# A change to a kernel

A Trainium2 kernel in Tile. Each change is traced through the code before it is run; then its result is given, and at the end why.

## The inputs

From the reference program:

~~~python
D_MODEL = 1024
BATCH = 1
SEQ = 512
DEPTH = 2
N_A_LAYERS = DEPTH // 2
N_B_LAYERS = DEPTH - N_A_LAYERS
EXPAND = 2
D_A = EXPAND * D_MODEL
POOL_WINDOWS = (2, 4, 8, 16)
N_POOL_GROUPS = len(POOL_WINDOWS)
POOL_GW = D_A // N_POOL_GROUPS
ATTN_PAIRS = ((128, 1), (512, 4), (2048, 16))
N_GROUPS = len(ATTN_PAIRS)
N_HEADS = 16
HEAD_DIM = D_MODEL // N_HEADS
D_B = N_HEADS * HEAD_DIM
BLK = 128
DN_ALPHA = (2 * DEPTH) ** 0.25
DN_BETA = (8 * DEPTH) ** -0.25
LN_EPS = 1e-5
NEG_INF = -1e30
DEPTH_2 = 1
MIX_W = 1024
CONV_K = 3
CONV_GROUPS = 8
HEAD_DIM_2 = 64
N_KV = 4
HPG = N_HEADS // N_KV
KV_W = N_KV * HEAD_DIM_2
L_CMP = 32
STRIDE_CMP = 16
CMP_HIDDEN = 128
L_SEL = 64
N_SEL_BLOCKS = 16
WINDOW = 512
Q_BLOCK = 16
CHUNK = 128
GM_GROUPS = 8
GM_GW = MIX_W // GM_GROUPS
N_BRANCH = 3
EPS = 1e-6
NEG = -1e30
A_OFF = 0
A_COLS = 4 * MIX_W
B_OFF = A_OFF + A_COLS
B_COLS = 2 * MIX_W + 6 * KV_W + 3 * N_HEADS
C_OFF = B_OFF + B_COLS
C_COLS = 3 * MIX_W
G_OFF = C_OFF + C_COLS
def setup_inputs(seed=0):
    out = dict(first_inputs(seed))
    for name, value in second_inputs(seed + 1).items():
        if name != "x":
            out[name + "_2"] = value
    for name, value in third_inputs(seed + 2).items():
        if name != "x":
            out[name + "_3"] = value
    return out
def setup_inputs(seed=0):
    import zlib
    import numpy as np
    out = dict(_drawn_inputs(seed))
    spreads = {}
    factors = {'norm2_w_3': 3.184}
    for name, (base, spread) in spreads.items():
        noise = np.random.default_rng([zlib.crc32(name.encode()), seed]).standard_normal(out[name].shape)
        drawn = base * np.exp(spread * noise) if base else spread * noise
        out[name] = __import__('jax').numpy.asarray(drawn.astype(out[name].dtype))
    for name, factor in factors.items():
        out[name] = (out[name] * factor).astype(out[name].dtype)
    return out
~~~

## The kernel

This version passes the check below. Parts that the changes do not touch are left out, as marked.

~~~python
import math
from contextlib import ExitStack
import numpy as np
import concourse.bass as bass
import concourse.tile as tile
from concourse import mybir
F32 = mybir.dt.float32
F32R = mybir.dt.float32r
I32 = mybir.dt.int32
U8 = mybir.dt.uint8
AF = mybir.ActivationFunctionType
ALU = mybir.AluOpType
AX = mybir.AxisListType
PSUM = bass.MemoryType.PSUM
P = 128
S = 512
D = 1024
NT = S // P
KT = D // P
ALPHA = 4.0 ** 0.25
LN_EPS = 1e-5
EPS = 1e-6
NEG = -1e30
POOL_W = (2, 4, 8, 16)
SLOPES_1 = [[2.0 ** (-8.0 * (g * 16 + h + 1) / 48) for h in range(16)] for g in range(3)]
# ... lines 26 to 34 left out
class K:
    def __init__(self, ctx, tc, I):
        self.tc, self.nc, self.I = tc, tc.nc, I
        self.tasks, self.cols = [], {}
        ep = ctx.enter_context
        self.const = ep(tc.tile_pool(name="const", bufs=1))
        self.wp = ep(tc.tile_pool(name="wp", bufs=3))
        self.big = ep(tc.tile_pool(name="big", bufs=6))
        self.wk = ep(tc.tile_pool(name="wk", bufs=2))
        self.sm = ep(tc.tile_pool(name="sm", bufs=3))
        self.mmp = ep(tc.tile_pool(name="mmp", bufs=3, space=PSUM))
        self.sp = ep(tc.tile_pool(name="sp", bufs=2, space=PSUM))
        self.tp = ep(tc.tile_pool(name="tp", bufs=2, space=PSUM))
        self.op = ep(tc.tile_pool(name="op", bufs=1, space=PSUM))
        self.dr = ep(tc.tile_pool(name="dr", bufs=1, space=bass.MemoryType.DRAM))
    def b16(self, dt=F32, shape=(P, KT, S), name="b"):
        return self.big.tile(list(shape), dt, name=name, tag="b16")
    def f(self, name, shape=(P, S), dt=F32):
        return self.wk.tile(list(shape), dt, name=name, tag="f", bufs=8)
    def qt(self, name, shape=(P, S), dt=F32):
        return self.wk.tile(list(shape), dt, name=name, tag="q", bufs=2)
    def a(self, name, shape=(P, S), dt=F32):
        return self.wk.tile(list(shape), dt, name=name, tag="a", bufs=6)
    def x4(self, name, shape=(P, D), dt=F32):
        return self.wk.tile(list(shape), dt, name=name, tag="x4", bufs=6)
    def small(self, shape, tag="sm", dt=F32, bufs=None):
        return self.sm.tile(list(shape), dt, name=tag, tag=tag, bufs=bufs)
    def mm(self, shape=(P, S), name="mm"):
        return self.mmp.tile(list(shape), F32, name=name, tag="mm")
    def ps_s(self, shape=(P, S)):
        return self.sp.tile(list(shape), F32, name="S", tag="S")
    def ps_t(self, shape=(P, NT, P)):
        return self.tp.tile(list(shape), F32, name="T", tag="T")
    def ps_o(self, shape=(P, S)):
        return self.op.tile(list(shape), F32, name="O", tag="O")
    def col(self, name, shape):
        t = self.const.tile(list(shape), F32, name=name)
# ... lines 72 to 78 stand in the diff
        t = self.x4("row", (P, n))
        self.nc.sync.dma_start(out=t, in_=bass.AP(tensor=ap.tensor, offset=ap.offset, ap=[[0, P], [1, n]]))
        return t
    def wraw(self, src, kt, n):
        r = self.wp.tile([P, kt, n], F32, name="wr", tag="wr", bufs=3)
        self.nc.sync.dma_start(out=r, in_=src)
        return r
    def w(self, src, kt, n=P):
        with self.tc.high_priority():
            r = self.wraw(src, kt, n)
            h = self.wp.tile([P, kt, n], F32R, name="wh", tag="wh")
            l = self.wp.tile([P, kt, n], F32R, name="wl", tag="wl")
            self.nc.scalar.activation(h, r, AF.Copy)
            self.nc.vector.tensor_sub(l, r, h.bitcast(F32))
        return h, l
    def split(self, hi, lo, src):
        self.nc.scalar.activation(hi, src, AF.Copy)
        self.nc.vector.tensor_sub(lo, src, hi.bitcast(F32))
    def prod_a(self, ps, w, x, kt, first=True, last=True, tok=slice(0, S), k0=0):
        mm = self.nc.tensor.matmul
        (wh, wl), (xh, xl) = w, x
        for k in range(kt):
            mm(ps, lhsT=wh[:, k], rhs=xh[:, k0 + k, tok], start=first and k == 0, stop=False)
            mm(ps, lhsT=wh[:, k], rhs=xl[:, k0 + k, tok], start=False, stop=False)
            mm(ps, lhsT=wl[:, k], rhs=xh[:, k0 + k, tok], start=False, stop=last and k == kt - 1)
    def form_a(self, src, x, kt=KT, tok=slice(0, S), n=P):
        w = self.w(src, kt, n)
        ps = self.mm((n, tok.stop - tok.start))
        self.prod_a(ps, w, x, kt, tok=tok)
        return ps
    def prod_b(self, ps, ws, x, sel, kts, k0=0, first=True, last=True):
# ... lines 110 to 127 left out
    def form_b(self, src, x, evac, sels, kts=(4, 4), k0w=0, k0x=0, pair=True):
        ws = self.w_b(src, k0w, kts)
        n = len(sels)
        i = 0
        while i < n:
            c = 2 if pair and i + 1 < n else 1
            ps = self.mm((P, c, 256))
            for j in range(c):
                self.prod_b(ps[:, j], ws, x, sels[i + j], kts, k0=k0x)
            evac(i, c, ps)
            i += c
    def rsqrt(self, v, n, mult, eps):
        nc = self.nc
        x = self.small((P, n), "rs_x")
        nc.vector.tensor_scalar(x, v, mult, eps, op0=ALU.mult, op1=ALU.add)
        y = self.small((P, n), "rs_y")
        s = self.small((P, n), "rs_s", I32)
        nc.vector.tensor_scalar(s, x.bitcast(I32), 1, None, op0=ALU.logical_shift_right)
        nc.vector.tensor_scalar(y.bitcast(I32), s, -1.0, float(0x5F3759DF), op0=ALU.mult, op1=ALU.add)
        a = self.small((P, n), "rs_a")
        for _ in range(3):
            nc.vector.tensor_mul(a, y, y)
            nc.vector.tensor_mul(a, a, x)
            nc.vector.tensor_scalar(a, a, -0.5, 1.5, op0=ALU.mult, op1=ALU.add)
            nc.vector.tensor_mul(y, y, a)
        return y
    def mean_rstd(self, halves, eps):
# ... lines 155 to 158 left out
        mv = self.small((P, 2), "mv")
        nc.vector.bn_aggr(mv, st)
        return mv[:, 0:1], self.rsqrt(mv[:, 1:2], 1, 1.0, eps)
    def bcast_tok(self, src, n=NT):
# ... lines 163 to 166 left out
    def ln_stats(self, st, j, y):
        t = self.ps_t()
        for n in range(NT):
            self.nc.tensor.transpose(t[:, n], y[:, n * P:(n + 1) * P], self.ident)
        for n in range(NT):
            self.nc.vector.bn_stats(st[:, n, j], t[:, n])
    def ln_end(self, st, eps):
        mv = self.small((P, NT, 2), "mv4", bufs=1)
        for n in range(NT):
            self.nc.vector.bn_aggr(mv[:, n], st[:, n])
        m = self.bcast_tok(mv[:, :, 0])
        return m, self.bcast_tok(self.rsqrt(mv[:, :, 1], NT, 1.0, eps))
    def rms_add(self, ps, j, x, kt=KT):
# ... lines 180 to 182 left out
        self.nc.tensor.matmul(ps, lhsT=self.ones, rhs=sq, start=j == 0, stop=j == kt - 1)
    def rms_end(self, ps, n=NT):
# ... lines 185 to 190 left out
    def modulate(self, j, x, r, A, B, dst):
        t = self.f("md")
        self.nc.vector.tensor_mul(t, x, r)
        self.nc.scalar.activation(t, t, AF.Identity, scale=A[:, j:j + 1], bias=B[:, j:j + 1])
        self.split(dst[0][:, j], dst[1][:, j], t)
# ... lines 196 to 226 left out
    def bg(self, n):
        for _ in range(n):
            if self.tasks:
                self.tasks.pop(0)()
# ... lines 231 to 235 left out
        self.ident = self.col("ident", (P, P))
# ... lines 237 to 242 left out
def block1(k, xT):
    nc, I = k.nc, k.I
    acc = k.b16(name="xT")
# ... lines 246 to 255 left out
    for half in range(2):
        z = None
        for g in (2 * half, 2 * half + 1):
# ... lines 259 to 280 left out
            for m in range(4):
                ps = k.form_a(I["w_in_a"][16 + 4 * g + m], x)
                sg = k.f("sg")
                nc.scalar.activation(sg, ps, AF.Silu)
                ps = k.form_a(I["w_grp_a"][g, m], (pg[:, 0], pg[:, 1]), kt=4)
                t = k.f("zt")
                nc.vector.scalar_tensor_tensor(t, ps, scale_a[:, 4 * g + m:4 * g + m + 1], sg, op0=ALU.mult, op1=ALU.mult)
                kk = 4 * (g % 2) + m
                k.split(z[0][:, kk], z[1][:, kk], t)
                k.bg(1)
        for j in range(8):
            ps = k.form_a(I["w_out_a"][j, :, 8 * half:8 * half + 8], z)
            a = acc[:, j]
            if half == 0:
                nc.vector.scalar_tensor_tensor(a, a, ALPHA, ps, op0=ALU.mult, op1=ALU.add)
            else:
                nc.vector.tensor_add(a, a, ps)
                k.ln_stats(st, j, a)
            k.bg(1)
    h1 = k.b16(F32R, name="h1h"), k.b16(F32R, name="h1l")
    mean, rstd = k.ln_end(st, LN_EPS)
    for j in range(8):
        a = acc[:, j]
        ln_apply(k, 0, j, a, mean, rstd)
        k.split(h1[0][:, j], h1[1][:, j], a)
    return acc, h1
def ln_apply(k, l, j, a, mean, rstd):
    nc = k.nc
# ... lines 309 to 315 stand in the diff
        nc.scalar.dma_start(out=accd[:, 4 * q:4 * q + 4], in_=acc[:, 4 * q:4 * q + 4])
    ctx = ctx_steps(k)
# ... lines 318 to 325 stand in the diff
    M, L = (mgt[:, 11], mgt[:, 12]), (mgt[:, 13], mgt[:, 14])
    nat = [lambda t, kk, n=n: t[:, kk, n * P:(n + 1) * P] for n in range(NT)]
    perm = [lambda t, kk, n=n: t[:, kk, n:S:NT] for n in range(NT)]
    V = [None] * 3
    for j in range(8):
        if j % 2 == 0:
            for g in range(3):
                V[g] = k.x4(f"v{g}", (P, NT, 256))
                k.form_b(I["w_v"][4 * g + j // 2], h1,
                         lambda i, c, ps, g=g: nc.scalar.activation(V[g][:, i:i + c], ps, AF.Copy),
                         nat if g == 0 else perm)
        q, kk = [None] * 3, [None] * 3
        for g in range(3):
            for nm, dst, src in (("q", q, I["w_in_b"]), ("k", kk, I["w_k"])):
                ps = k.form_a(src[8 * g + j], h1)
                t = k.f("qk")
                o, i_ = (t, ps) if g == 0 else (t.rearrange("p (r i) -> p r i", r=NT), ps.rearrange("p (i r) -> p r i", r=NT))
                if nm == "q":
                    nc.scalar.activation(o, i_, AF.Copy, scale=0.125)
# ... lines 345 to 361 stand in the diff
                    pe = k.a("pe", (P, 2, 256))
                    blocks = []
                    for a in range(2):
                        n = 2 * n2 + a
                        qa = (q[0] if g == 0 else q[1])[r, n * P:(n + 1) * P]
                        c0 = 0
# ... lines 368 to 380 stand in the diff
                    tps = k.ps_t()
                    for a, b in blocks:
                        nc.tensor.transpose(tps[:, 2 * a + b], pe[:, a, b * P:(b + 1) * P], k.ident)
                    pt = k.a("pt", (P, NT, P))
                    b0 = 2 * blocks[0][0] + blocks[0][1]
                    if n2:
                        nc.scalar.activation(pt[:, b0:], tps[:, b0:], AF.Copy)
                    else:
# ... lines 389 to 403 stand in the diff
    sgt = k.b16(name="sgt")
    for j in range(8):
        ps = k.form_a(I["w_in_b"][24 + j], h1)
        nc.scalar.activation(sgt[:, j], ps, AF.Silu)
    acc = k.b16(name="acc1")
    for q in range(2):
        nc.sync.dma_start(out=acc[:, 4 * q:4 * q + 4], in_=accd[:, 4 * q:4 * q + 4])
    stp = mgt[:, 0:2].rearrange("p a b c -> p (a b c)").rearrange("p (a b) -> p a b", a=NT)
    nc.vector.tensor_copy(stp[:, :, :16], M[1])
    nc.vector.tensor_copy(stp[:, :, 16:], L[1])
    def permute(src, n, to_nat, tag):
        tps = k.ps_t((n, NT, P))
        for r in range(NT):
            nc.tensor.transpose(tps[:, r], src[:, r], k.ident)
        row = k.f("prow", (n, S))
        if to_nat:
            nc.vector.tensor_copy(row.rearrange("p (i r) -> p r i", r=NT), tps)
        else:
            nc.vector.tensor_copy(row.rearrange("p (r i) -> p r i", r=NT), tps.rearrange("p a b -> p (a b)").rearrange("p (i r) -> p r i", r=NT))
        tp2 = k.ps_t((P, NT, n))
        for r in range(NT):
            nc.tensor.transpose(tp2[:, r], row[:, r * P:(r + 1) * P], k.ident[:n, :n])
# ... lines 426 to 450 left out
    mg = k.b16(F32R, name="mgh"), k.b16(F32R, name="mgl")
    for j in range(8):
        t0, t1 = k.ps_t(), k.ps_t()
        for n in range(NT):
            nc.tensor.transpose(t0[:, n], O0[:, n, 2 * j:2 * j + 2].rearrange("p a b -> p (a b)"), k.ident)
        c = k.f("mc")
        nc.scalar.activation(c, t0.rearrange("p a b -> p (a b)"), AF.Copy)
        for n in range(NT):
            nc.tensor.transpose(t1[:, n], O1[:, n, 2 * j:2 * j + 2].rearrange("p a b -> p (a b)"), k.ident)
# ... lines 460 to 462 left out
        k.split(mg[0][:, j], mg[1][:, j], c)
    st = k.small((P, NT, 8, 6), "bst", bufs=1)
    for j in range(8):
        ps = k.form_a(I["w_out_b"][j], mg)
        a = acc[:, j]
        nc.vector.scalar_tensor_tensor(a, a, ALPHA, ps, op0=ALU.mult, op1=ALU.add)
        k.ln_stats(st, j, a)
    mean, rstd = k.ln_end(st, LN_EPS)
    ss = k.mm((1, S))
    for j in range(8):
        ln_apply(k, 1, j, acc[:, j], mean, rstd)
        nc.sync.dma_start(out=x2d[:, j], in_=acc[:, j])
        k.rms_add(ss, j, acc[:, j])
# ... lines 476 to 482 stand in the diff
    for j in js:
        th = k.f("th")
        nc.scalar.activation(th, k.form_a(I["w_g2"][8 * i + j], hT), AF.Tanh, scale=0.5)
        ps = k.form_a(I["w_br"][i, j], y)
        if i == 0:
            nc.vector.scalar_tensor_tensor(mT[:, j], th, 1.0, ps, op0=ALU.add, op1=ALU.mult)
        else:
            nc.vector.scalar_tensor_tensor(th, th, 1.0, ps, op0=ALU.add, op1=ALU.mult)
            nc.gpsimd.tensor_add(mT[:, j], mT[:, j], th)
def branch_a(k, hT):
    nc, I = k.nc, k.I
    cw, cb = k.col("conv_w", (P, 8, 3)), k.col("conv_b", (P, 8))
    y = k.b16(F32R, name="yAh"), k.b16(F32R, name="yAl")
    m = []
    yield y, m
    for j in range(8):
        cg = k.f("cg")
        nc.scalar.activation(cg, k.form_a(I["w_a2"][8 + j], hT), AF.Copy)
        u = k.f("cu", (P, S + 2))
        nc.gpsimd.memset(u[:, :2], 0.0)
        nc.vector.tensor_mul(u[:, 2:], cg, k.form_a(I["w_a2"][16 + j], hT))
        c = k.f("cc")
        nc.vector.tensor_scalar(c, u[:, :S], cw[:, j, 0:1], cb[:, j:j + 1], op0=ALU.mult, op1=ALU.add)
        nc.vector.scalar_tensor_tensor(c, u[:, 1:S + 1], cw[:, j, 1:2], c, op0=ALU.mult, op1=ALU.add)
        nc.vector.scalar_tensor_tensor(c, u[:, 2:], cw[:, j, 2:3], c, op0=ALU.mult, op1=ALU.add)
# ... lines 508 to 513 left out
    m.append(k.b16(name="mT"))
# ... lines 515 to 517 left out
def block2(k, hT, x2d, x3d):
    nc, I = k.nc, k.I
    nat = [lambda t, kk, n=n: t[:, kk, n * P:(n + 1) * P] for n in range(NT)]
# ... lines 521 to 524 left out
    kcmp = k.const.tile([P, 2, 2, 32], F32, name="kcmp")
    nc.gpsimd.memset(kcmp, 0.0)
    vbd = k.const.tile([64, 2, 2, 64], F32, name="vbd")
    nc.gpsimd.memset(vbd, 0.0)
    for nm in ("k", "v"):
        kg = k.b16(shape=(P, 16, 125), name="kg")
        nc.sync.dma_start(out=kg[:, :, 124], in_=I["pos_c" + nm])
        for tl in range(2):
            ps = k.form_a(I["w_c" + nm][tl], hT)
            for hf in range(2):
                hh = 2 * tl + hf
                v = ps[64 * hf:64 * hf + 64].rearrange("p (j m b) -> p b m j", m=8, b=2)
                for b in range(2):
                    for mh in range(2):
                        o = kg[64 * b:64 * b + 64, 8 * mh:8 * mh + 8, 31 * hh:31 * hh + 31]
                        i_ = v[:, b, :, mh:mh + 31]
                        if mh:
                            nc.vector.tensor_copy(o, i_)
                        else:
                            nc.scalar.activation(o, i_, AF.Copy)
        ph = k.mm((P, 125))
        for q in range(4):
            w1 = k.wraw(I[f"w_c{nm}1"][:, 4 * q:4 * q + 4], 4, P)
            for m in range(4):
                mm_i = 4 * q + m
# ... lines 550 to 560 stand in the diff
            pk = pk.rearrange("p (a b j) -> p a b j", a=2, b=2)
            for par in range(2):
# ... lines 563 to 569 stand in the diff
                nc.tensor.matmul(pv, lhsT=hs[:, 2 * kp:2 * kp + 2].rearrange("p a b -> p (a b)"), rhs=w2, start=True, stop=True)
                for i in range(2):
                    nc.vector.tensor_copy(vbd[32 * i:32 * i + 32, kp, i], pv[32 * i:32 * i + 32])
    KK, VV = [], []
    for b in range(2):
        t = k.x4("ks", (P, 2, S))
        for tl in range(2):
            nc.scalar.activation(t[:, tl], k.form_a(I["w_ks"][2 * b + tl], hT), AF.Copy)
        KK.append(t)
    for b in range(2):
        t = k.x4("vs", (P, NT, 256))
        k.form_b(I["w_vs"][b], hT, lambda i, c, ps, t=t: nc.vector.tensor_copy(t[:, i:i + c], ps), nat)
        VV.append(t)
    ps = k.form_a(I["w_gl"], hT, n=48)
    gt = k.f("gt", (48, S))
    nc.scalar.activation(gt, ps, AF.Copy)
# ... lines 586 to 592 stand in the diff
    ON = k.b16(shape=(P, NT, 16, 64), name="ON")
    fill = branch_a(k, hT)
    yA, mA = next(fill)
    for kp in range(2):
        for i in range(4):
            q = k.qt("q")
            nc.scalar.activation(q, k.form_a(I["w_q2"][4 * kp + i], hT), AF.Copy, scale=0.125)
            hs = slice(8 * kp + i, 8 * kp + i + 5, 4)
            sps = k.ps_s((P, NT, 2, 32))
            for n in range(NT):
                nc.tensor.matmul(sps[:, n].rearrange("p a b -> p (a b)"), lhsT=q[:, n * P:(n + 1) * P],
                                 rhs=kcmp[:, kp].rearrange("p a b -> p (a b)"), start=True, stop=True)
            sb = k.a("sb", (P, NT, 2, 32))
            for par in range(2):
                nc.vector.scalar_tensor_tensor(sb[:, :, par], RC, SLOPES_2[8 * kp + 4 * par + i], sps[:, :, par], op0=ALU.mult, op1=ALU.add)
            m = k.small((P, NT, 2), "cm")
            nc.vector.tensor_reduce(m, sb, axis=AX.X, op=ALU.max)
            nc.vector.tensor_sub(sb, sb, m[:, :, :, None].to_broadcast([P, NT, 2, 32]))
            pe = k.a("pe", (P, NT, 2, 32))
            nc.scalar.activation(pe, sb, AF.Exp)
            l = k.small((P, NT, 2), "cl")
            nc.vector.tensor_reduce(l, pe, axis=AX.X, op=ALU.add)
            nc.vector.reciprocal(l, l)
            nc.vector.tensor_mul(l, l, gN[:, :, hs, 0])
            nc.vector.tensor_scalar(l[:, 0], l[:, 0], vc0, None, op0=ALU.mult)
            tps = k.ps_t((64, NT, P))
            for n in range(NT):
                nc.tensor.transpose(tps[:, n], pe[:, n].rearrange("p a b -> p (a b)"), k.ident)
            pt = k.a("pt", (64, NT, P))
            nc.scalar.activation(pt, tps, AF.Copy)
            po = k.ps_o((P, NT, 2, 64))
# ... lines 624 to 626 left out
            for par in range(2):
# ... lines 628 to 630 left out
                B = k.f("B")
                nc.gpsimd.tensor_scalar(B, RS, SLOPES_2[h], 0.0, op0=ALU.mult, op1=ALU.add)
                po = k.ps_o((P, NT, 2, 64))
                lt = k.small((P, NT, 2), "lt")
                for n in range(NT):
                    W = (n + 1) * P
                    for b in range(2):
                        sps = k.ps_s((P, W))
                        nc.tensor.matmul(sps, lhsT=q[rr, n * P:(n + 1) * P], rhs=KK[b][rr, kp, :W], start=True, stop=True)
                        sb = k.a("sb", (P, W))
# ... lines 641 to 645 left out
                        tps = k.ps_t((P, n + 1, P))
                        for c in range(n + 1):
                            nc.tensor.transpose(tps[:, c], pe[:, c * P:(c + 1) * P], k.ident)
                        pt = k.a("pt", (P, n + 1, P))
# ... lines 650 to 667 left out
    for j in range(8):
        z = k.f("cz")
        nc.scalar.activation(z, k.form_a(I["w_z2"][j], hT), AF.Silu)
        tps = k.ps_t()
# ... lines 672 to 683 left out
    def evac(i, c, ps, cc):
        nc.scalar.activation(vN[:, i:i + c, cc * 256:(cc + 1) * 256], ps, AF.Gelu_apprx_tanh)
        if cc == 3:
            for n in range(i, i + c):
                a = vN[:, n]
                mean, rstd = k.mean_rstd([a[:, :512], a[:, 512:]], EPS)
# ... lines 690 to 692 left out
    for cc in range(4):
        k.form_b(I["w_v2"][cc], hT, lambda i, c, ps, cc=cc: evac(i, c, ps, cc), nat)
    y = k.b16(F32R, name="yCh"), k.b16(F32R, name="yCl")
    for j in range(8):
# ... lines 697 to 700 left out
        sps = k.ps_s((P, NT, P))
# ... lines 702 to 709 left out
    mo = k.b16(F32R, name="moh"), k.b16(F32R, name="mol")
    for j in range(8):
        nc.scalar.activation(mo[0][:, j], mT[:, j], AF.Copy, scale=0.5)
        nc.vector.scalar_tensor_tensor(mo[1][:, j], mT[:, j], 0.5, mo[0][:, j].bitcast(F32), op0=ALU.mult, op1=ALU.subtract)
    res = k.b16(name="x2r")
    for q in range(4):
        nc.sync.dma_start(out=res[:, 2 * q:2 * q + 2], in_=x2d[:, 2 * q:2 * q + 2])
    acc = k.b16(name="acc2")
    ss = k.ps_o((1, S))
    for j in range(8):
        ps = k.form_a(I["w_out2"][j], mo)
        nc.scalar.activation(acc[:, j], ps, AF.Copy)
        k.rms_add(ss, j, acc[:, j])
    r = k.rms_end(ss)
    ss = k.ps_o((1, S))
    g = k.cols["G2"]
    for j in range(8):
        a = acc[:, j]
        nc.vector.tensor_mul(a, a, r)
        nc.vector.scalar_tensor_tensor(a, a, g[:, j:j + 1], res[:, j], op0=ALU.mult, op1=ALU.add)
        nc.sync.dma_start(out=x3d[:, j], in_=a)
        k.rms_add(ss, j, a)
    r = k.rms_end(ss)
    h = k.b16(F32R, name="h3h"), k.b16(F32R, name="h3l")
# ... lines 734 to 749 stand in the diff
    k.ctxd = k.dr.tile([P, 8, 2, P], F32, name="ctxd")
    A, B = k.cols["Ac"], k.cols["Bc"]
    hc = k.b16(F32R, shape=(P, 2, KT, CT), name="hc")
    x = (hc[:, 0], hc[:, 1])
    ss = k.mm((1, CT))
    for q in range(4):
        t = k.f("ctx", (P, 2, CT))
        nc.sync.dma_start(out=t, in_=I["ctx"][:, 2 * q:2 * q + 2])
# ... lines 758 to 760 left out
    for q in range(4):
        t = k.f("ctx", (P, 2, CT))
        nc.sync.dma_start(out=t, in_=I["ctx"][:, 2 * q:2 * q + 2])
        nc.vector.tensor_mul(t, t, r[:, None, :].to_broadcast([P, 2, CT]))
        for j in range(2):
            c = 2 * q + j
            nc.scalar.activation(t[:, j], t[:, j], AF.Identity, scale=A[:, c:c + 1], bias=B[:, c:c + 1])
        k.split(x[0][:, 2 * q:2 * q + 2], x[1][:, 2 * q:2 * q + 2], t)
    yield
    vc = k.b16(shape=(P, 2, D), name="vc")
    sels = [lambda t, kk, n=n: t[:, kk, n * P:(n + 1) * P] for n in range(2)]
    for cc in range(4):
        k.form_b(I["w_i3"][cc], x, lambda i, c, ps, cc=cc: nc.scalar.activation(vc[:, i:i + c, cc * 256:(cc + 1) * 256], ps, AF.Copy), sels)
        yield
    for h in range(8):
# ... lines 776 to 791 stand in the diff
                nc.tensor.transpose(tps[:, 2 * d + c], kk[:, d, c * P:(c + 1) * P], k.ident)
        kn = nl.rearrange("p d (c i) -> p (d c) i", i=P)
        nc.vector.tensor_copy(kn, tps)
        po = k.ps_o((P, 2, P))
        for d in range(2):
            for c in range(2):
                nc.tensor.matmul(po[:, d], lhsT=kn[:, 2 * d + c], rhs=vc[:, c, h * P:(h + 1) * P], start=c == 0, stop=c == 1)
        st = kk[:, 0].rearrange("p (d i) -> p d i", i=P)
        nc.scalar.activation(st, po, AF.Copy)
        nc.sync.dma_start(out=k.ctxd[:, h], in_=st)
# ... lines 802 to 870 stand in the diff
    nc.sync.dma_start(out=SS[:, 1, NT - 1], in_=k.ctxd[:, h, 1])
    for d in range(2):
# ... lines 873 to 879 stand in the diff
        for c in cs:
            nc.tensor.matmul(ps[:, c], lhsT=kn[:, c], rhs=V[:, c, hv], start=True, stop=True)
        for c in cs:
            o = c + 1 if d == 0 else c - 1
            nc.vector.scalar_tensor_tensor(SS[:, d, o], SS[:, d, c], dec[:, d, c:c + 1], ps[:, c], op0=ALU.mult, op1=ALU.add)
    po = k.ps_o((P, NT, P))
    for c in range(NT):
        cs = slice(c * P, (c + 1) * P)
        nc.tensor.matmul(po[:, c], lhsT=A[:, c], rhs=V[:, c, hv], start=True, stop=False)
        nc.tensor.matmul(po[:, c], lhsT=QI[:, 0, cs], rhs=SS[:, 0, c], start=False, stop=False)
        nc.tensor.matmul(po[:, c], lhsT=QI[:, 1, cs], rhs=SS[:, 1, c], start=False, stop=True)
    ss = k.small((P, NT), "ss4")
    o = k.f("o3", (P, NT, P))
    for c in range(NT):
        nc.scalar.activation(o[:, c], po[:, c], AF.Square, accum_out=ss[:, c:c + 1])
    r = k.rsqrt(ss, NT, 1.0 / P, EPS)
    nc.vector.tensor_mul(o, po, r[:, :, None].to_broadcast([P, NT, P]))
    sg = k.f("sg3")
    nc.scalar.activation(sg, k.form_a(I["w_gg3"][h], hT), AF.Silu)
    tps = k.ps_t()
    for c in range(NT):
        nc.tensor.transpose(tps[:, c], o[:, c], k.ident)
    nc.vector.scalar_tensor_tensor(sg, tps.rearrange("p a b -> p (a b)"), gnw, sg, op0=ALU.mult, op1=ALU.mult)
    k.split(y[0][:, h], y[1][:, h], sg)
def block3(k, hT, x3d, out):
    nc, I = k.nc, k.I
    nat = [lambda t, kk, n=n: t[:, kk, n * P:(n + 1) * P] for n in range(NT)]
    rst = k.wk.tile([P, S], F32, name="rst", tag="cR", bufs=1)
    nc.sync.dma_start(out=rst, in_=I["rst"])
    masks = k.const.tile([P, len(LEVELS) + 2, P], U8, name="masks")
    mf = k.x4("mf", (P, len(LEVELS) + 2, P))
    nc.sync.dma_start(out=mf, in_=I["masks"])
    nc.vector.tensor_copy(masks, mf)
    gnw = k.col("gnw", (P, 1))
# ... lines 914 to 974 stand in the diff
        nc.scalar.activation(mo[0][:, j], yT[:, j], AF.Copy, scale=0.5)
        nc.vector.scalar_tensor_tensor(mo[1][:, j], yT[:, j], 0.5, mo[0][:, j].bitcast(F32), op0=ALU.mult, op1=ALU.subtract)
    res = k.b16(name="x3r")
    for q in range(4):
        nc.sync.dma_start(out=res[:, 2 * q:2 * q + 2], in_=x3d[:, 2 * q:2 * q + 2])
    ss = k.ps_o((1, S))
    g = k.cols["gt1"]
    for j in range(8):
        ps = k.form_a(I["w_out3"][j], mo)
        nc.vector.scalar_tensor_tensor(res[:, j], ps, g[:, j:j + 1], res[:, j], op0=ALU.mult, op1=ALU.add)
        k.rms_add(ss, j, res[:, j])
    r = k.rms_end(ss)
    h2 = k.b16(F32R, name="h4h"), k.b16(F32R, name="h4l")
    for j in range(8):
        k.modulate(j, res[:, j], r, k.cols["A4"], k.cols["B4"], h2)
    fw, fb = k.colb("fdw", (P, NF, 9)), k.col("fdb", (P, NF))
    g, fin = k.cols["gt2"], k.vec("final_w")
    acc = k.b16(name="acc3")
    ss = k.ps_o((1, S))
    for c0 in range(0, NF, 4):
        nk = min(4, NF - c0)
        ft = k.b16(F32R, shape=(P, 2, 4, S), name="ft")
        for jj in range(nk):
            j = c0 + jj
# ... lines 999 to 1010 left out
        for j in range(8):
# ... lines 1012 to 1017 left out
            if c0 + nk == NF:
                nc.vector.scalar_tensor_tensor(a, a, g[:, j:j + 1], res[:, j], op0=ALU.mult, op1=ALU.add)
                k.rms_add(ss, j, a)
    r = k.rms_end(ss)
    for j in range(8):
        a = acc[:, j]
        nc.vector.scalar_tensor_tensor(a, a, fin[:, j:j + 1], r, op0=ALU.mult, op1=ALU.mult)
        nc.sync.dma_start(out=out[:, j], in_=a)
def body(tc, I, out):
    nc = tc.nc
    with ExitStack() as ctx:
        k = K(ctx, tc, I)
        k.setup()
        x2d = k.dr.tile([P, KT, S], F32, name="x2d")
        x3d = k.dr.tile([P, KT, S], F32, name="x3d")
        c2, c3, cc3 = (k.sc[:, i] for i in range(3))
        for n, i, c, g in (("Bc", 0, cc3, None), ("Ac", 1, cc3, ("norm1_w",))):
            k.add_vec(n, "w_mod", "b_mod", i, c, g, g is not None)
        k.add_vec("B2", "w_ada", "b_ada", 0, c2)
        k.add_vec("A2", "w_ada", "b_ada", 1, c2, ("g_pre",), True)
        k.add_vec("G2", "w_ada", "b_ada", 2, c2, ("g_post",))
        k.add_vec("B3", "w_mod", "b_mod", 0, c3)
        k.add_vec("A3", "w_mod", "b_mod", 1, c3, ("norm1_w",), True)
        k.add_vec("gt1", "w_mod", "b_mod", 2, c3)
        k.add_vec("B4", "w_mod", "b_mod", 3, c3)
# ... lines 1043 to 1049 stand in the diff
    k, n = w.shape
    return w.reshape(k // P, P, n // P, P).transpose(2, 1, 0, 3)
def pack_b(w):
    k, n = w.shape
    return w.reshape(k // P, P, n // 256, 256).transpose(2, 1, 0, 3)
def pack_c(w):
    k, n = w.shape
    return w.reshape(k // P, P, n // S, S).transpose(2, 1, 0, 3)
def cols(v):
    return v.reshape(-1, P).T
def constants():
    f = np.float32
    p = np.arange(P)[:, None]
    out = {"ident": np.eye(P, dtype=f), "invcnt": np.repeat((1.0 / np.arange(1, 17, dtype=f))[None], P, 0)}
# ... lines 1064 to 1152 left out
    I = {n[3:]: nc.dram_tensor(n, v.shape, mybir.dt.from_np(v.dtype), kind="ExternalInput").ap() for n, v in arrays.items()}
# ... lines 1154 to 1158 left out
~~~

## The check

Each version is built for the chip and then run in the instruction-level simulator with its race detector on. The run must end, and the outputs must be finite and agree with the reference within bounds. A version can fail by a data race, a semaphore race, a deadlock, NaN or inf, wrong values, a read of memory that it has not written, or a refusal by the build. The simulator fills memory that was never written with NaN and refuses most reads of bytes that still belong to an earlier tile. Tile gives a tile its slot at its first write; tiles of one tag take their slots in the order in which the code first writes them, while other ready work may be reordered; a deadlock over slots is found when the kernel is built. The race detector takes semaphore waits and drains, with what follows from them, as order. Queue order serves between TensorE's matmuls and transposes, except in the row-tile case below; on another engine it does not order a compute instruction's write after an earlier compute instruction's read, whatever the distance. It also counts as data races, when nothing orders them, two engines on one PSUM bank and 32-partition quadrant, reads included; two matmuls from different row tiles of one tiling mode into one bank and quadrant; and two Pool instructions in which different Q7 cores both read or both write the same 16 partitions, the cores being counted from each operand's start partition. A wait on an engine's compute instruction covers its earlier compute instructions. Most reads of SBUF or PSUM bytes last written under another tensor's name are refused, padding included.

## Change 1, to the kernel above

~~~diff
--- before.py
+++ after.py
@@ -72,7 +72,7 @@
         self.nc.sync.dma_start(out=t, in_=self.I[name])
         return t
     def colb(self, name, shape):
-        t = self.wk.tile(list(shape), F32, name=name, tag="B", bufs=5)
+        t = self.wk.tile(list(shape), F32, name=name, tag="B", bufs=4)
         self.nc.sync.dma_start(out=t, in_=self.I[name])
         return t
     def row(self, ap, n=D):
@@ -309,7 +309,7 @@
     nc.vector.tensor_sub(a, a, mean)
     nc.vector.tensor_mul(a, a, rstd)
     nc.scalar.activation(a, a, AF.Identity, scale=k.vec("ln_g", l)[:, j:j + 1], bias=k.vec("ln_b", l)[:, j:j + 1])
-def block1b(k, acc, h1, x2d, A, B):
+def block1b(k, acc, h1, x2d):
     nc, I = k.nc, k.I
     accd = k.dr.tile([P, KT, S], F32, name="accd")
     for q in range(2):
@@ -318,8 +318,6 @@
     next(ctx)
     R = k.wk.tile([P, 4, P], F32, name="R", tag="cR", bufs=1)
     nc.sync.dma_start(out=R, in_=I["R"])
-    R0 = R[:, 0:2].rearrange("p a b -> p (a b)")
-    R12 = R[:, 2:4]
     O0 = k.b16(shape=(P, NT, 16, 64), name="O0")
     O1 = k.b16(shape=(P, NT, 16, 64), name="O1")
     mgt = k.x4("mgt", (P, 16, NT, 16))
@@ -345,17 +343,16 @@
                 else:
                     nc.vector.tensor_copy(o, i_)
                 dst[g] = t
-        for hh in range(2):
-            h = 2 * j + hh
-            r = slice(64 * hh, 64 * hh + 64)
-            B0 = k.wk.tile([P, 256], F32, name="B", tag="B", bufs=5)
-            nc.gpsimd.tensor_scalar(B0, R0, SLOPES_1[0][h], None, op0=ALU.mult)
-            B1 = k.wk.tile([P, 2, P], F32, name="B", tag="B", bufs=5)
-            for i in range(2):
-                nc.gpsimd.tensor_scalar(B1[:, i], R12[:, i], SLOPES_1[1 + i][h], None, op0=ALU.mult)
+        for g in range(2):
             po = k.ps_o((P, 2, NT, 64))
-            hv = (h % 4) * 64
-            for g in range(2):
+            for hh in range(2):
+                h = 2 * j + hh
+                r = slice(64 * hh, 64 * hh + 64)
+                hv = (h % 4) * 64
+                B = k.wk.tile([P, 2, P], F32, name="B", tag="B", bufs=4)
+                for i in range(2):
+                    nc.gpsimd.tensor_scalar(B[:, i], R[:, 2 * g + i], SLOPES_1[g + (i if g else 0)][h], 0.0, op0=ALU.mult, op1=ALU.add)
+                B = B.rearrange("p a b -> p (a b)")
                 for n2 in range(2):
                     sps = k.ps_s((P, 2, 256))
                     sb = k.a("sb", (P, 2, 256))
@@ -368,13 +365,11 @@
                         if g == 0:
                             c0 = P if n == 0 else 0
                             nc.tensor.matmul(sps[:, a, c0:], lhsT=qa, rhs=kk[0][r, (n - 1) * P + c0:(n + 1) * P], start=True, stop=True)
-                            Bt = B0
                         else:
                             nc.tensor.matmul(sps[:, a, :P], lhsT=qa, rhs=kk[1][r, n * P:(n + 1) * P], start=True, stop=True)
                             nc.tensor.matmul(sps[:, a, P:], lhsT=q[2][r, n * P:(n + 1) * P], rhs=kk[2][r, n * P:(n + 1) * P], start=True, stop=True)
-                            Bt = B1.rearrange("p a b -> p (a b)")
                         m = M[g][:, n, h:h + 1]
-                        nc.vector.tensor_tensor_reduce(out=sb[:, a, c0:], in0=sps[:, a, c0:], in1=Bt[:, c0:], scale=-1.0, scalar=3e38,
+                        nc.vector.tensor_tensor_reduce(out=sb[:, a, c0:], in0=sps[:, a, c0:], in1=B[:, c0:], scale=-1.0, scalar=3e38,
                                                        op0=ALU.add, op1=ALU.min, accum_out=m)
                         nc.scalar.activation(pe[:, a, c0:], sb[:, a, c0:], AF.Exp, bias=m, scale=-1.0, accum_out=L[g][:, n, h:h + 1])
                         blocks += [(a, b) for b in range(c0 // P, 2)]
@@ -389,15 +384,15 @@
                         nc.vector.tensor_copy(pt[:, b0:], tps[:, b0:])
                     for a, b in blocks:
                         n = 2 * n2 + a
-                        if g == 0:
-                            rhs = V[0][:, n - 1 + b, hv:hv + 64]
-                        else:
-                            rhs = V[1 + b][:, n, hv:hv + 64]
+                        rhs = (V[0][:, n - 1 + b, hv:hv + 64] if g == 0 else V[1 + b][:, n, hv:hv + 64])
                         first = b == 0 or (g == 0 and n == 0)
-                        nc.tensor.matmul(po[:, g, n], lhsT=pt[:, 2 * a + b], rhs=rhs, start=first, stop=b == 1)
-            nc.vector.tensor_copy(O0[:, :, h], po[:, 0])
-            nc.scalar.activation(O1[:, :, h], po[:, 1], AF.Copy)
-            k.bg(4)
+                        nc.tensor.matmul(po[:, hh, n], lhsT=pt[:, 2 * a + b], rhs=rhs, start=first, stop=b == 1)
+                k.bg(2)
+            o = (O0, O1)[g][:, :, 2 * j:2 * j + 2].rearrange("p n h d -> p h n d")
+            if g == 0:
+                nc.vector.tensor_copy(o, po)
+            else:
+                nc.scalar.activation(o, po, AF.Copy)
             next(ctx, None)
     for _ in ctx:
         pass
@@ -476,7 +471,7 @@
     r = k.rms_end(ss)
     h = k.b16(F32R, name="h2h"), k.b16(F32R, name="h2l")
     for j in range(8):
-        k.modulate(j, acc[:, j], r, A, B, h)
+        k.modulate(j, acc[:, j], r, k.cols["A2"], k.cols["B2"], h)
     return h
 def branch(k, i, y, hT, mT, js=range(8)):
     nc, I = k.nc, k.I
@@ -550,11 +545,11 @@
                 nc.tensor.matmul(ph, lhsT=w1[:, m], rhs=kg[:, mm_i], start=mm_i == 0, stop=mm_i == 15)
         pb = k.small((P, 1), "pb", bufs=2)
         nc.vector.tensor_copy(pb, ph[:, 124:125])
-        hs = k.wk.tile([P, 4, 32], F32, name="hs", tag="B", bufs=5)
+        hs = k.wk.tile([P, 4, 32], F32, name="hs", tag="B", bufs=4)
         nc.vector.memset(hs, 0.0)
         nc.scalar.activation(hs[:, :, :31], ph[:, :124].rearrange("p (h j) -> p h j", h=4), AF.Silu, bias=pb)
         if nm == "k":
-            w2 = k.wk.tile([P, P], F32, name="w2", tag="B", bufs=5)
+            w2 = k.wk.tile([P, P], F32, name="w2", tag="B", bufs=4)
             nc.sync.dma_start(out=w2, in_=I["w_ck2"])
             pk = k.mm((P, P))
             nc.tensor.matmul(pk, lhsT=w2, rhs=hs.rearrange("p a b -> p (a b)"), start=True, stop=True)
@@ -563,7 +558,7 @@
                 rr = slice(64 * par, 64 * par + 64)
                 nc.vector.tensor_copy(kcmp[rr, :, par], pk[rr, :, par])
         else:
-            w2 = k.wk.tile([P, 64], F32, name="w2", tag="B", bufs=5)
+            w2 = k.wk.tile([P, 64], F32, name="w2", tag="B", bufs=4)
             nc.sync.dma_start(out=w2, in_=I["w_cv2"])
             for kp in range(2):
                 pv = k.mm((64, 64))
@@ -586,7 +581,7 @@
     tps = k.ps_t((P, NT, 48))
     for n in range(NT):
         nc.tensor.transpose(tps[:, n], gt[:, n * P:(n + 1) * P], k.ident[:48, :48])
-    gN = k.wk.tile([P, NT, 16, 3], F32, name="gN", tag="B", bufs=5)
+    gN = k.wk.tile([P, NT, 16, 3], F32, name="gN", tag="B", bufs=4)
     gv = gN.rearrange("p n h b -> p n (h b)")
     nc.scalar.activation(gv, tps, AF.Tanh, scale=0.5)
     nc.vector.tensor_scalar(gv, gv, 0.5, 0.5, op0=ALU.mult, op1=ALU.add)
@@ -734,16 +729,14 @@
     for j in range(8):
         k.modulate(j, acc[:, j], r, k.cols["A3"], k.cols["B3"], h)
     return h
-def decay(k, ps2, kk, sp):
+def decay(k, ps2, t, sp, tp=None):
     nc = k.nc
     for d in range(2):
-        nc.vector.tensor_scalar(kk[:, d], ps2[d], -40.0, None, op0=ALU.max)
-    nc.scalar.activation(sp, kk, AF.Exp, scale=-1.0)
+        nc.vector.tensor_scalar(t[:, d], ps2[d], -40.0, None, op0=ALU.max)
+    nc.scalar.activation(sp, t, AF.Exp, scale=-1.0)
     nc.scalar.activation(sp, sp, AF.Ln, bias=1.0)
-    nc.gpsimd.tensor_add(kk, kk, sp)
-    nc.scalar.activation(kk, kk, AF.Exp, scale=-1.0)
+    nc.vector.tensor_add(t, t, sp)
     nc.vector.tensor_scalar(sp, sp, LOG_G_MIN, None, op0=ALU.min)
-    return kk, sp
 def ctx_steps(k):
     nc, I = k.nc, k.I
     CT = 256
@@ -776,16 +769,17 @@
         pf = k.form_a(I["w_f3"][h], x, tok=slice(0, CT))
         pb = k.form_a(I["w_f3"][8 + h], x, tok=slice(0, CT))
         w = k.x4("cx", (P, 4, CT))
-        kk, nl = decay(k, (pf, pb), w[:, :2], w[:, 2:])
+        kk, nl = w[:, :2], w[:, 2:]
+        decay(k, (pf, pb), kk, nl)
         one = k.ones.to_broadcast([P, CT])
         for d in range(2):
             nc.vector.tensor_tensor_scan(nl[:, d], one, nl[:, d], 0.0, op0=ALU.mult, op1=ALU.add)
         e = k.small((P, 1), "pe_c")
         nc.vector.tensor_scalar(e, nl[:, 0, CT - 1:CT], -1.0, None, op0=ALU.mult)
-        nc.scalar.activation(nl[:, 0], nl[:, 0], AF.Exp, bias=e)
-        nc.scalar.activation(nl[:, 1], nl[:, 1], AF.Exp, scale=-1.0)
-        nc.vector.tensor_mul(kk[:, 0], kk[:, 0], nl[:, 0])
-        nc.vector.tensor_mul(kk[:, 1, 1:], kk[:, 1, 1:], nl[:, 1, :CT - 1])
+        nc.vector.tensor_sub(kk[:, 0], nl[:, 0], kk[:, 0])
+        nc.vector.tensor_add(kk[:, 1, 1:], nl[:, 1, :CT - 1], kk[:, 1, 1:])
+        nc.scalar.activation(kk[:, 0], kk[:, 0], AF.Exp, bias=e)
+        nc.scalar.activation(kk[:, 1], kk[:, 1], AF.Exp, scale=-1.0)
         tps = k.ps_t()
         for d in range(2):
             for c in range(2):
@@ -802,69 +796,65 @@
         yield
 LEVELS = (128, 64, 32, 16, 8)
 DIAG = 4
-def gla_head(k, h, hT, V, rst, masks, gnw, DB, y):
+def gla_head(k, h, hT, V, R, rst, masks, gnw, DB, y):
     nc, I = k.nc, k.I
     pf = k.form_a(I["w_f3"][h], hT)
     pb = k.form_a(I["w_f3"][8 + h], hT)
-    kk, nl = decay(k, (pf, pb), k.x4("kk", (P, 2, S)), k.x4("sp", (P, 2, S)))
+    t, nl = k.x4("kk", (P, 2, S)), k.x4("sp", (P, 2, S))
+    decay(k, (pf, pb), t, nl)
     q = k.f("q3")
     nc.scalar.activation(q, k.form_a(I["w_q3"][h], hT), AF.Copy)
-    pp = k.x4("pp", (P, 2, S))
+    pp = R[:, 1::2]
     nc.vector.tensor_tensor_scan(pp[:, 0], rst, nl[:, 0], 0.0, op0=ALU.mult, op1=ALU.add)
     nc.vector.memset(pp[:, 1, 0:1], 0.0)
     nc.vector.tensor_tensor_scan(pp[:, 1, 1:], nl[:, 1, :S - 1], rst[:, 1:], 0.0, op0=ALU.add, op1=ALU.mult)
+    nc.vector.tensor_sub(R[:, 0], R[:, 1], t[:, 0])
+    nc.vector.tensor_add(R[:, 2], R[:, 3], t[:, 1])
     dd = k.x4("dd", (P, 2, S))
     b8 = lambda t: t.rearrange("p (b l) -> p b l", l=DIAG)
     pm = [b8(pp[:, d])[:, :, DIAG // 2:DIAG // 2 + 1].to_broadcast([P, S // DIAG, DIAG]) for d in range(2)]
     nc.vector.tensor_sub(b8(dd[:, 0]), b8(pp[:, 0]), pm[0])
-    nc.gpsimd.tensor_sub(b8(dd[:, 1]), pm[1], b8(pp[:, 1]))
-    QD, KD = k.x4("QD", (P, 2, S)), k.x4("KD", (P, 2, S))
+    nc.vector.tensor_sub(b8(dd[:, 1]), pm[1], b8(pp[:, 1]))
+    QD = k.x4("QD", (P, 2, S))
     nc.scalar.activation(QD, dd, AF.Exp, scale=-1.0)
-    nc.scalar.activation(KD, dd, AF.Exp)
     nc.vector.tensor_mul(QD, QD, q[:, None, :].to_broadcast([P, 2, S]))
-    nc.gpsimd.tensor_mul(KD, KD, kk)
+    nc.vector.tensor_sub(dd, dd, t)
+    nc.scalar.activation(dd, dd, AF.Exp)
     for d in range(2):
         ps = k.ps_s((P, NT, P))
         for c in range(NT):
-            nc.tensor.matmul(ps[:, c], lhsT=KD[:, d, c * P:(c + 1) * P], rhs=QD[:, d, c * P:(c + 1) * P], start=True, stop=True)
+            nc.tensor.matmul(ps[:, c], lhsT=dd[:, d, c * P:(c + 1) * P], rhs=QD[:, d, c * P:(c + 1) * P], start=True, stop=True)
         nc.vector.copy_predicated(DB[:, d], masks[:, len(LEVELS) + d:len(LEVELS) + d + 1, :].to_broadcast([P, NT, P]), ps)
     A = k.f("A", (P, NT, P))
     nc.vector.tensor_add(A, DB[:, 0], DB[:, 1])
     for li, L in enumerate(LEVELS):
         hl, nb = L // 2, S // L
         E = k.x4("E", (P, 2, S))
-        ev = E.rearrange("p d (b l) -> p (d b) l", l=L)
-        pv = pp.rearrange("p d (b l) -> p (d b) l", l=L)
-        pm = pv[:, :, hl:hl + 1].to_broadcast([P, 2 * nb, hl])
-        nc.vector.tensor_sub(ev[:, :, :hl], pm, pv[:, :, :hl])
-        nc.gpsimd.tensor_sub(ev[:, :, hl:], pv[:, :, hl:], pm)
+        rv, ev = (t.rearrange("p d (b l) -> p d b l", l=L) for t in (R, E))
+        mid = lambda a: a[:, :, :, hl:hl + 1].to_broadcast([P, 2, nb, hl])
+        nc.vector.tensor_sub(ev[:, :, :, :hl], mid(rv[:, 1::2]), rv[:, 0::3, :, :hl])
+        nc.vector.tensor_sub(ev[:, :, :, hl:], rv[:, 2:0:-1, :, hl:], mid(rv[:, 3::-2]))
         nc.scalar.activation(E, E, AF.Exp, scale=-1.0)
-        KS, QM = k.a("KS"), k.a("QM")
-        b3 = lambda t: t.rearrange("p (b l) -> p b l", l=L)
-        nc.gpsimd.tensor_mul(b3(KS)[:, :, :hl], b3(kk[:, 0])[:, :, :hl], ev[:, :nb, :hl])
-        nc.vector.tensor_mul(b3(KS)[:, :, hl:], b3(kk[:, 1])[:, :, hl:], ev[:, nb:, hl:])
-        nc.gpsimd.tensor_mul(b3(QM)[:, :, :hl], b3(q)[:, :, :hl], ev[:, nb:, :hl])
-        nc.vector.tensor_mul(b3(QM)[:, :, hl:], b3(q)[:, :, hl:], ev[:, :nb, hl:])
+        nc.vector.tensor_mul(E[:, 1], E[:, 1], q)
         ps = k.ps_s((P, NT, P))
         for c in range(NT):
-            nc.tensor.matmul(ps[:, c], lhsT=KS[:, c * P:(c + 1) * P], rhs=QM[:, c * P:(c + 1) * P], start=True, stop=True)
+            nc.tensor.matmul(ps[:, c], lhsT=E[:, 0, c * P:(c + 1) * P], rhs=E[:, 1, c * P:(c + 1) * P], start=True, stop=True)
         nc.vector.copy_predicated(A, masks[:, li:li + 1, :].to_broadcast([P, NT, P]), ps)
     tot = k.small((P, 2, NT), "tot")
     c4 = lambda t: t.rearrange("p (c i) -> p c i", i=P)
-    nc.vector.tensor_copy(tot[:, 0], c4(pp[:, 0])[:, :, P - 1])
-    nc.vector.tensor_add(tot[:, 1], c4(pp[:, 1])[:, :, P - 1], c4(nl[:, 1])[:, :, P - 1])
-    dd = k.x4("dd", (P, 2, S))
-    for d in range(2):
-        nc.vector.tensor_sub(c4(dd[:, d]), tot[:, d, :, None].to_broadcast([P, NT, P]), c4(pp[:, d]))
+    nc.vector.tensor_scalar(tot[:, 0], c4(pp[:, 0])[:, :, P - 1], -1.0, None, op0=ALU.mult)
+    nc.vector.scalar_tensor_tensor(tot[:, 1], c4(pp[:, 1])[:, :, P - 1], -1.0, c4(nl[:, 1])[:, :, P - 1], op0=ALU.mult, op1=ALU.subtract)
     dec = k.small((P, 2, NT), "dec")
-    nc.scalar.activation(dec, tot, AF.Exp, scale=-1.0)
-    QI = k.x4("QI", (P, 2, S))
+    nc.scalar.activation(dec, tot, AF.Exp)
+    QI, KI = k.x4("QI", (P, 2, S)), k.x4("KI", (P, 2, S))
     nc.scalar.activation(QI[:, 0], pp[:, 0], AF.Exp, scale=-1.0)
-    nc.scalar.activation(QI[:, 1], dd[:, 1], AF.Exp, scale=-1.0)
-    nc.scalar.activation(dd[:, 0], dd[:, 0], AF.Exp, scale=-1.0)
-    nc.scalar.activation(dd[:, 1], pp[:, 1], AF.Exp, scale=-1.0)
-    nc.gpsimd.tensor_mul(QI, QI, q[:, None, :].to_broadcast([P, 2, S]))
-    nc.vector.tensor_mul(dd, dd, kk)
+    for c in range(NT):
+        cs = slice(c * P, (c + 1) * P)
+        nc.scalar.activation(QI[:, 1, cs], pp[:, 1, cs], AF.Exp, bias=tot[:, 1, c:c + 1])
+        if c < NT - 1:
+            nc.scalar.activation(KI[:, 0, cs], R[:, 0, cs], AF.Exp, bias=tot[:, 0, c:c + 1])
+    nc.scalar.activation(KI[:, 1, P:], R[:, 2, P:], AF.Exp, scale=-1.0)
+    nc.vector.tensor_mul(QI, QI, q[:, None, :].to_broadcast([P, 2, S]))
     SS = k.x4("SS", (P, 2, NT, P))
     hv = slice(h * P, (h + 1) * P)
     nc.sync.dma_start(out=SS[:, 0, 0], in_=k.ctxd[:, h, 0])
@@ -873,7 +863,7 @@
         tps = k.ps_t()
         cs = (0, 1, 2) if d == 0 else (3, 2, 1)
         for c in cs:
-            nc.tensor.transpose(tps[:, c], dd[:, d, c * P:(c + 1) * P], k.ident)
+            nc.tensor.transpose(tps[:, c], KI[:, d, c * P:(c + 1) * P], k.ident)
         kn = k.f("kn", (P, NT, P))
         nc.scalar.activation(kn[:, min(cs):max(cs) + 1], tps[:, min(cs):max(cs) + 1], AF.Copy)
         ps = k.ps_s((P, NT, P))
@@ -914,61 +904,47 @@
     dww, dwb = k.colb("dww", (P, 8, 31)), k.col("dwb", (P, 8))
     clw, clb = k.col("clw", (P, 8)), k.col("clb", (P, 8))
     nc.vector.tensor_scalar(dww, dww, 0.5, None, op0=ALU.mult)
-    cy = k.b16(name="cy")
-    bst = k.wk.tile([P, NT, 8, 6], F32, name="bst", tag="B", bufs=5)
-    for j in range(8):
+    V = k.b16(shape=(P, NT, D), name="V3")
+    for cc in range(4):
+        k.form_b(I["w_i3"][cc], hT, lambda i, c, ps, cc=cc: nc.scalar.activation(V[:, i:i + c, cc * 256:(cc + 1) * 256], ps, AF.Copy), nat)
+    cyd = k.dr.tile([P, KT, S], F32, name="cyd")
+    bst = k.small((P, NT, 8, 6), "bst", bufs=1)
+    DB = k.const.tile([P, 2, NT, P], F32, name="DB")
+    nc.gpsimd.memset(DB, 0.0)
+    R = k.b16(shape=(P, 2, 4, S), name="R3")
+    y = k.b16(F32R, name="yhgh"), k.b16(F32R, name="yhgl")
+    for j in range(8):
+        gla_head(k, j, hT, V, R[:, j % 2], rst, masks, gnw, DB, y)
         th = k.f("th")
         nc.scalar.activation(th, k.form_a(I["w_cvb"][j], hT), AF.Tanh, scale=0.5)
         u = k.f("uc", (P, S + 30))
         nc.gpsimd.memset(u[:, :15], 0.0)
         nc.gpsimd.memset(u[:, S + 15:], 0.0)
         nc.vector.scalar_tensor_tensor(u[:, 15:S + 15], th, 1.0, k.form_a(I["w_cva"][j], hT), op0=ALU.add, op1=ALU.mult)
-        c = cy[:, j]
+        c = k.f("cy")
         nc.vector.tensor_scalar(c, u[:, :S], dww[:, j, 0:1], dwb[:, j:j + 1], op0=ALU.mult, op1=ALU.add)
         for t in range(1, 31):
             nc.vector.scalar_tensor_tensor(c, u[:, t:t + S], dww[:, j, t:t + 1], c, op0=ALU.mult, op1=ALU.add)
-        tps = k.ps_t()
-        for n in range(NT):
-            nc.tensor.transpose(tps[:, n], c[:, n * P:(n + 1) * P], k.ident)
-        for n in range(NT):
-            nc.vector.bn_stats(bst[:, n, j], tps[:, n])
-    V = k.b16(shape=(P, NT, D), name="V3")
-    for cc in range(4):
-        k.form_b(I["w_i3"][cc], hT, lambda i, c, ps, cc=cc: nc.scalar.activation(V[:, i:i + c, cc * 256:(cc + 1) * 256], ps, AF.Copy), nat)
-    mv = k.small((P, NT, 2), "mv4", bufs=1)
-    for n in range(NT):
-        nc.vector.bn_aggr(mv[:, n], bst[:, n])
-    rs = k.rsqrt(mv[:, :, 1], NT, 1.0, EPS)
-    bc = []
-    for src in (mv[:, :, 0], rs):
-        tps = k.ps_t()
-        for n in range(NT):
-            nc.tensor.transpose(tps[:, n], src[:, n:n + 1].to_broadcast([P, P]), k.ident)
-        t = k.f("bcs")
-        nc.scalar.activation(t, tps.rearrange("p a b -> p (a b)"), AF.Copy)
-        bc.append(t)
+        k.ln_stats(bst, j, c)
+        nc.sync.dma_start(out=cyd[:, j], in_=c)
+    yT = k.b16(name="yT")
+    for j in range(8):
+        th = k.f("th")
+        nc.scalar.activation(th, k.form_a(I["w_ghg"][j], hT), AF.Tanh, scale=0.5)
+        nc.vector.scalar_tensor_tensor(yT[:, j], th, 1.0, k.form_a(I["w_hg_out"][j], y), op0=ALU.add, op1=ALU.mult)
+    mean, rstd = k.ln_end(bst, EPS)
     y = k.b16(F32R, name="ycvh"), k.b16(F32R, name="ycvl")
     for j in range(8):
-        c = cy[:, j]
-        nc.vector.tensor_sub(c, c, bc[0])
-        nc.gpsimd.tensor_mul(c, c, bc[1])
-        t = k.f("cs")
-        nc.scalar.activation(t, c, AF.Silu, scale=clw[:, j:j + 1], bias=clb[:, j:j + 1])
-        k.split(y[0][:, j], y[1][:, j], t)
-    yT = k.b16(name="yT")
+        c = k.f("cy")
+        nc.sync.dma_start(out=c, in_=cyd[:, j])
+        nc.vector.tensor_sub(c, c, mean)
+        nc.vector.tensor_mul(c, c, rstd)
+        nc.scalar.activation(c, c, AF.Silu, scale=clw[:, j:j + 1], bias=clb[:, j:j + 1])
+        k.split(y[0][:, j], y[1][:, j], c)
     for j in range(8):
         th = k.f("th")
         nc.scalar.activation(th, k.form_a(I["w_gcv"][j], hT), AF.Tanh, scale=0.5)
-        nc.vector.scalar_tensor_tensor(yT[:, j], th, 1.0, k.form_a(I["w_cv_out"][j], y), op0=ALU.add, op1=ALU.mult)
-    DB = k.const.tile([P, 2, NT, P], F32, name="DB")
-    nc.gpsimd.memset(DB, 0.0)
-    y = k.b16(F32R, name="yhgh"), k.b16(F32R, name="yhgl")
-    for h in range(8):
-        gla_head(k, h, hT, V, rst, masks, gnw, DB, y)
-    for j in range(8):
-        th = k.f("th")
-        nc.scalar.activation(th, k.form_a(I["w_ghg"][j], hT), AF.Tanh, scale=0.5)
-        nc.vector.scalar_tensor_tensor(th, th, 1.0, k.form_a(I["w_hg_out"][j], y), op0=ALU.add, op1=ALU.mult)
+        nc.vector.scalar_tensor_tensor(th, th, 1.0, k.form_a(I["w_cv_out"][j], y), op0=ALU.add, op1=ALU.mult)
         nc.gpsimd.tensor_add(yT[:, j], yT[:, j], th)
     mo = k.b16(F32R, name="y3h"), k.b16(F32R, name="y3l")
     for j in range(8):
@@ -1043,7 +1019,7 @@
         k.add_vec("A4", "w_mod", "b_mod", 4, c3, ("norm2_w",), True)
         k.add_vec("gt2", "w_mod", "b_mod", 5, c3)
         acc, h1 = block1(k, I["xT"])
-        h2 = block1b(k, acc, h1, x2d, k.cols["A2"], k.cols["B2"])
+        h2 = block1b(k, acc, h1, x2d)
         h3 = block2(k, h2, x2d, x3d)
         block3(k, h3, x3d, out)
 def pack_a(w):
~~~

### Trace

1. The hunks in order.
- `colb`, `hs`, `w2`, `gN`: tag "B" goes from 5 to 4 slots.
- `block1b`: loses its `A, B` parameters; `modulate` reads `k.cols["A2"]` and `k.cols["B2"]`.
- Attention loop: `g` becomes outer and `hh` inner; one bias tile `B` per (g, hh); `po[:, hh, n]`; `k.bg(2)` inside `hh`; evacuation of two heads at once.
- `decay`: leaves `t` as a logarithm. `ctx_steps`: adds logs before Exp.
- `gla_head`: takes `R` (four rows of S); `KD`, `KS`, `QM` and `pp` go, `KI` comes.
- `block3`: heads and convolution interleave, `cy` spills to DRAM `cyd`, `bst` moves to the small pool, and the gated branches swap order.

2. Tag B. Do four slots suffice? In `block1b` each `B` is read only by the `tensor_tensor_reduce` calls of its own (g, hh), so slots rotate with no tile held past two `n2` trips. In `block2`, `hs` and `w2` end with their matmuls and `gN` lives on. In `block3`, `dww` stays and `bst` has left the tag; `fdw` comes after it dies. The printed lines show no more than three live at once.

3. Bias values. g=0: `R[:, 0]`, `R[:, 1]`, both with `SLOPES_1[0]`, as the old `R0`. g=1: `R[:, 2]` with slope row 1 and `R[:, 3]` with row 2, as the old `B1`. The flattened `B` is 256 wide and `c0` slices it as before. The Pool form with `0.0` and `ALU.add` reads SBUF only, which is legal for Pool.

4. `po` is (P, 2, 4, 64), 512 fp32, exactly one bank. Does one group's `first_mm` harm another? The Trainium skill's PSUM page says a start clears written bits over the whole bank, not data. At hh=0, n=0, g=0 the only block is b=1 and `first` is true. At n=1 the order is b=0 with start, then b=1 accumulating; the following group starts only afterwards. At hh=1, n=3, g=1 the same pair runs last. No two groups are open together, and finished data survives.

5. Evacuation: `O0[:, :, 2j:2j+2]` is [P, 4, 2, 64], rearranged to [P, 2, 4, 64], matching `po`. That is three free dims. j=0 fills heads 0–1, j=7 heads 14–15; every head is covered once for each of O0 and O1.

6. `k.bg(2)` now runs while `po` holds hh=0 results, with `op` at one slot. Could a task ask for `ps_o` and wait on an evacuation that comes later? The tasks come from `add_vec`, on lines left out; nothing printed shows them using `ps_o`. The count is 8 per j before and after. `next(ctx)`, which does use `ps_o`, still follows the evacuation, 16 times in all as before, so that side cannot block.

7. `A2`/`B2`: the old call looked them up before `block1b`; the new lookup is later, when at least as many tasks have run.

8. `decay`: t = x + softplus(-x) = softplus(x), so the old key factor is exp(-t). `nl` is still the clamped `sp`, and the add reads `sp` before the min; Tile orders that pair.

9. `ctx_steps`: forward is exp(nl0 - t0 + e) with e = -total, the old product. Backward row: element 0 stays t, elements 1..255 become nl[:255] + t, then Exp at scale -1, again the old product. `tensor_sub(kk[:, 0], nl[:, 0], kk[:, 0])` writes over an identically indexed input, so no element is read after its overwrite. Both rows are complete before the transposes.

10. `gla_head` rows: R1 = pp0, R3 = pp1, R0 = pp0 - t0, R2 = pp1 + t1. Who writes each before a read? The scan fills R1; memset on column 0 and a scan on 1..511 fill R3; a sub and an add fill R0 and R2 entirely. All four lie under the name `R3`, whose shape 2·4·512·4 bytes is 16 KiB, the b16 size. Head j=2 rewrites half 0 that head 0 read; it is one tile, and Tile tracks write-after-read by access.

11. Level loop, L=128: hl=64, nb=4; L=8: hl=4, nb=64. `rv[:, 1::2]` picks rows 1, 3; `0::3` rows 0, 3; `2:0:-1` rows 2, 1; `3::-2` rows 3, 1.
- E0 lower: pm0 - pp0 + t0, the old KS lower.
- E1 lower: pm1 - pp1, the old QM lower.
- E0 upper: pp1 + t1 - pm1, the old KS upper.
- E1 upper: pp0 - pm0, the old QM upper.
All exponents are non-negative before scale -1, so Exp stays at or below 1. The lower and upper writes cover E fully.

12. Are these operands legal? Free dims are (2, nb, hl), three of them; passing `tensor_sub(sb, sb, m...to_broadcast([P, NT, 2, 32]))` has as many. The negative steps are -512 and -1024 elements. The skill's SBUF page reports VectorE reads stepping one row backwards as measured, and the step field is 16 bits. Whether the builder's slicing accepts a negative Python step cannot be seen here; it stays the main open point.

13. Diagonal: `QD` reads dd through ACT before `tensor_sub(dd, dd, t)` overwrites it, and Tile orders that. exp(dd - t) equals the old KD.

14. Inter-chunk: tot0 = -pp0 end; tot1 = -pp1 end - nl1 end; dec = Exp(tot) matches. QI1 = exp(pp1 + tot1), the old exp(-(tot - pp1)). KI0 = exp(R0 + tot0) for chunks 0..2, and KI1 = exp(-R2) for chunks 1..3. Is chunk 3 of KI0 or chunk 0 of KI1 read unwritten? The transposes use (0, 1, 2) for d=0 and (3, 2, 1) for d=1, so neither is touched.

15. x4 slots, six: kk, sp, dd, QD, then E five times, QI, KI, SS. kk dies at `tensor_sub(dd, dd, t)`; dd and QD at the diagonal matmuls; sp at tot1. By the sixth and later first writes the oldest tiles depend on nothing newer, so no cycle.

16. b16 slots, six: hT pair, V, R, y pair make exactly six. `yT` is first written after the last head, when V and R are free. `ycvh` takes the other of those; `ycvl` waits for the hg pair, whose reads end in the preceding loop. `y3h` has the slot left by then, `y3l` waits for hT or ycv, which are finished. No cycle.

17. f slots, eight: q3, A, two kn, o3, sg3, then th, uc, cy. Each dies within its own `j` trip; later `mean` and `rstd`, if from this tag, leave six for `cy` and `th`.

18. `cyd`: every j is written from `c` before its reload, and Tile tracks DRAM tiles as with `x2d`. In-place sub, mul and Silu on `c` repeat the old arithmetic. `ln_stats` and `ln_end(bst, EPS)` perform the old transposes, bn_stats, aggregation and broadcasts. `yT` is first assigned, then added; the sum has only swapped order.

19. Weighing: values match term by term, each slot tag unwinds, and no unwritten chunk is read. The riskiest new access is `rv[:, 2:0:-1, :, hl:]` with its mate `mid(rv[:, 3::-2])`; rows 2,1 against 3,1 are filled by the two scans and the line `nc.vector.tensor_add(R[:, 2], R[:, 3], t[:, 1])`. A refusal of the negative slice, and a hidden `ps_o` in a task, are the residual doubts. The forecast is a pass.

Verdict before the run: it passes the check (chance of passing: 77 in 100).

### Result

The version passed the check.

## Why change 1 passed

A near version produced NaN or inf:

~~~text
NonfiniteError: S_10001 has 15872 nonfinite elements, 96.875%
~~~

From that version to this one (the hunks that bear on the fault; 2 others are left out):

~~~diff
--- before.py
+++ after.py
@@ -472,5 +472,5 @@
     h = k.b16(F32R, name="h2h"), k.b16(F32R, name="h2l")
     for j in range(8):
-        k.modulate(j, acc[:, j], r, A, B, h)
+        k.modulate(j, acc[:, j], r, k.cols["A2"], k.cols["B2"], h)
     return h
 def branch(k, i, y, hT, mT, js=range(8)):
~~~

The easiest break was a name. The new attention loop binds `B = k.wk.tile([P, 2, P], F32, name="B", tag="B", bufs=4)` and then `B = B.rearrange("p a b -> p (a b)")` in `block1b`, whose old signature also called its shift vector `B`. The version holds because `k.modulate(j, acc[:, j], r, k.cols["A2"], k.cols["B2"], h)` fetches the shift by key, and the parameters are gone.

In the hunk shown the near version ends in `k.modulate(j, acc[:, j], r, A, B, h)`; since it ran as far as a numeric fault, `A` must still be bound there, so it kept the parameters. By Python's rebinding, which the code itself shows, that `B` is the last head's attention bias tile, so `B[:, j:j + 1]` adds columns of `R` times a slope as the shift of `h2`.

The message fits: 15872 is 96.875%, or 31 of every 32, of 16384. The first scores in `block2`, downstream of `h2`, match that: `sps[:, :, par]` of `k.ps_s((P, NT, 2, 32))` covers 128 × 4 × 32 = 16384 elements, and the last of each 32 columns is a zero column of `kcmp`, because `hs` is zeroed and filled only in `hs[:, :, :31]`, so it stays finite while `q` is finite. Likely the contents of `R` include mask-sized values whose products overflow in the scores; `R` is built on left-out lines, so that last link is not confirmed.

The rest holds because the log-domain factors equal the old products and every row of `R3` and every used chunk of `KI` is written before its read.

On a chip. No chip run of this version is shown, and a pass in the simulator leaves that open.

The trace in hindsight. The forecast was right, but the trace never met the real hazard. Step 7 compared only lookup times ("at least as many tasks have run") and missed that the local `B` rebinds the old parameter; step 3 examined `B` without noticing the clash.

Step 1 says "`KD`, `KS`, `QM` and `pp` go"; `pp` stays, as `pp = R[:, 1::2]`, and only its own tile goes. The other counts hold: 8 background tasks per j, 16 `next(ctx, None)` calls, 16 KiB for `R3`, six b16 tiles.

The pass settles the two doubts of step 12 and step 6 for the build and simulator: the negative slices and background tasks inside an open `po`. Step 6 and step 17 rested on left-out lines, as did step 11's sign claim, since `LOG_G_MIN` is not printed.

To carry over. When a rewritten loop introduces a local name, check whether that name is a parameter or outer variable still read further down the function, as `B` was by the final `modulate` call.
